# A change to a kernel

A Trainium2 kernel in raw Bass. Each change is traced through the code before it is run; then its result is given, and at the end why.

## The inputs

From the reference program:

~~~python
D_MODEL = 2048
BATCH = 1
SEQ = 512
DEPTH = 1
DEC_BATCH = 8
DEC_SEQ = 1
PAST_LEN = 1024
PAGE_SIZE = 128
MIX_WIDTH = D_MODEL
HEAD_DIM = 128
SB_HEADS = (MIX_WIDTH // 2) // HEAD_DIM
CM_DIM = 128
CM_HEADS = (MIX_WIDTH - SB_HEADS * HEAD_DIM) // CM_DIM
SB_W = SB_HEADS * HEAD_DIM
CM_W = CM_HEADS * CM_DIM
IN_W = 3 * SB_W + 2 * CM_W
CHUNK = 128
Q_BLOCK = 128
D_FF = ((8 * D_MODEL // 3 + 255) // 256) * 256
PLE_DIM = 256
EPS = 1e-6
SB_SCALE = 1.0 / math.sqrt(HEAD_DIM)
SB_BIAS_MIN = 2.0
SB_BIAS_MAX = 8.0
kernel_name = "hymba_stickbreak_chunkmlp_decode_step"
_drawn_inputs = setup_inputs
def setup_inputs(seed: int = 0) -> dict:
    key = jax.random.key(seed)
    ks = jax.random.split(key, 32)
    n_pages = PAST_LEN // PAGE_SIZE
    n_used = DEC_BATCH * n_pages
    n_phys = n_used + max(1, n_used // 4)
    def nrm(k, shape, s):
        return jax.random.normal(k, shape, jnp.float32) * s
    def gain(k, shape):
        return 1.0 + 0.1 * jax.random.normal(k, shape, jnp.float32)
    page_table = jax.random.permutation(ks[4], n_phys)[:n_used].reshape(DEC_BATCH, n_pages).astype(jnp.int32)
    sb_bias = (-jnp.linspace(SB_BIAS_MIN, SB_BIAS_MAX, SB_HEADS, dtype=jnp.float32)[None, :]
               + nrm(ks[25], (DEPTH, SB_HEADS), 0.1))
    return {
        "x_prompt": nrm(ks[0], (BATCH, SEQ, D_MODEL), 1.0),
        "x_sample": nrm(ks[1], (DEC_BATCH, DEC_SEQ, D_MODEL), 1.0),
        "cache_k": nrm(ks[2], (DEPTH, n_phys, PAGE_SIZE, SB_HEADS, HEAD_DIM), 1.0),
        "cache_v": nrm(ks[3], (DEPTH, n_phys, PAGE_SIZE, SB_HEADS, HEAD_DIM), 1.0),
        "page_table": page_table,
        "p_prompt": nrm(ks[5], (DEPTH, BATCH, SEQ, PLE_DIM), 1.0),
        "p_sample": nrm(ks[6], (DEPTH, DEC_BATCH, DEC_SEQ, PLE_DIM), 1.0),
        "g_mix": gain(ks[7], (DEPTH, D_MODEL)),
        "w_in": nrm(ks[8], (DEPTH, D_MODEL, IN_W), D_MODEL ** -0.5),
        "g_q": gain(ks[9], (DEPTH, HEAD_DIM)),
        "g_k": gain(ks[10], (DEPTH, HEAD_DIM)),
        "sb_bias": sb_bias,
        "sgu_ln_g": gain(ks[11], (DEPTH, CM_HEADS, CM_DIM)),
        "sgu_ln_b": nrm(ks[12], (DEPTH, CM_HEADS, CM_DIM), 0.02),
        "w_s": nrm(ks[13], (DEPTH, CM_HEADS, CHUNK, CHUNK), CHUNK ** -0.5),
        "b_s": gain(ks[14], (DEPTH, CM_HEADS, CHUNK)),
        "g_out_sb": gain(ks[15], (DEPTH, SB_W)),
        "g_out_cm": gain(ks[16], (DEPTH, CM_W)),
        "w_out": nrm(ks[17], (DEPTH, MIX_WIDTH, D_MODEL), MIX_WIDTH ** -0.5),
        "g_ffn": gain(ks[18], (DEPTH, D_MODEL)),
        "w_gate": nrm(ks[19], (DEPTH, D_MODEL, D_FF), D_MODEL ** -0.5),
        "w_up": nrm(ks[20], (DEPTH, D_MODEL, D_FF), D_MODEL ** -0.5),
        "w_down": nrm(ks[21], (DEPTH, D_FF, D_MODEL), D_FF ** -0.5),
        "g_ple": gain(ks[22], (DEPTH, D_MODEL)),
        "w_ple_gate": nrm(ks[23], (DEPTH, D_MODEL, D_MODEL), D_MODEL ** -0.5),
        "w_ple_proj": nrm(ks[24], (DEPTH, PLE_DIM, D_MODEL), PLE_DIM ** -0.5),
    }
def setup_inputs(seed=0):
    import zlib
    import numpy as np
    out = dict(_drawn_inputs(seed))
    spreads = {}
    factors = {'sgu_ln_b': 2.908, 'g_ple': 4.359}
    for name, (base, spread) in spreads.items():
        noise = np.random.default_rng([zlib.crc32(name.encode()), seed]).standard_normal(out[name].shape)
        drawn = base * np.exp(spread * noise) if base else spread * noise
        out[name] = __import__('jax').numpy.asarray(drawn.astype(out[name].dtype))
    for name, factor in factors.items():
        out[name] = (out[name] * factor).astype(out[name].dtype)
    return out
~~~

## The kernel

This version passes the check below. Parts that the changes do not touch are left out, as marked.

~~~python
from contextlib import ExitStack
import concourse.bass as bass
from concourse import mybir
F32 = mybir.dt.float32
F32R = mybir.dt.float32r
I32 = mybir.dt.int32
ALU = mybir.AluOpType
ACT = mybir.ActivationFunctionType
P = 128
D_MODEL = 2048
PROMPT = 512
SAMPLES = 8
TOK = PROMPT + SAMPLES
HALF = TOK // 2
HEADS = 8
PAGES = 8
# ... lines 17 to 20 left out
KT = D_MODEL // P
SLOTS = 16
FFN_GROUP = 4
FFN_CHUNKS = D_FF // P // FFN_GROUP
U_MLP = HEADS
# ... lines 26 to 29 left out
U_LOOP = U_FFN + 2 * FFN_GROUP
CHUNK_UNITS = 3 * FFN_GROUP
U_LAST_DOWN = U_LOOP + CHUNK_UNITS * (FFN_CHUNKS - 1)
U_PROJ = U_LAST_DOWN + FFN_GROUP
U_GATE = U_PROJ + 2
# ... lines 35 to 43 left out
def tiles_before(u):
# ... lines 45 to 53 left out
    if u <= U_PROJ:
        return T_LAST_DOWN + 4 * (u - U_LAST_DOWN)
# ... lines 56 to 62 stand in the diff
K_PER = 3
N_PAGES = SAMPLES * PAGES
# ... lines 65 to 68 left out
OFF = {0: 512, 1: 1024, 2: 896}
CELLS = 1280
def k_pages(period):
    if period < K_PERIOD:
        return range(0)
    first = K_PER * (period - K_PERIOD)
    return range(min(first, N_PAGES), min(first + K_PER, N_PAGES))
def build(nc, w_units, x_t, p_t, cache_k, cache_v, page_table, g_mix, g_out, g_ffn, g_ple, g_q, g_k,
          ln_g, ln_b, w_s_t, b_s, sb_bias, w_s00, y_t, k_t, v_t, chunk_v_t):
    q_rows_dram = nc.dram_tensor("q_rows_dram", (SAMPLES, HEADS * P), F32, kind="Internal").ap()
    with ExitStack() as ctx:
        def sb(name, shape, dt=F32, where=ctx):
            return where.enter_context(nc.sbuf_tensor(name, shape, dt))
        def sem(name):
            return ctx.enter_context(nc.semaphore(name))
        x_hi = sb("x_hi", [P, KT, TOK], F32R)
        x_lo = sb("x_lo", [P, KT, TOK], F32R)
        w_raw = sb("w_raw", [P, 2, SLOTS * P])
# ... lines 87 to 97 stand in the diff
            z_s = sb("z_s", [P, PAGES * HEADS], where=early)
            soft_s = sb("soft_s", [P, PAGES * HEADS], where=early)
            keep_s = sb("keep_s", [P, PAGES * HEADS], where=early)
# ... lines 101 to 106 stand in the diff
        with ExitStack() as late:
            proj = sb("proj", [P, KT, TOK], where=late)
        act_hi = sb("act_hi", [P, 2, FFN_GROUP, TOK], F32R)
        act_lo = sb("act_lo", [P, 2, FFN_GROUP, TOK], F32R)
        ones = sb("ones", [P, P])
        later = sb("later", [P, P])
# ... lines 113 to 115 left out
        one = sb("one", [P, 1])
        gain_mix = sb("gain_mix", [P, KT])
        gain_out = sb("gain_out", [P, KT])
        gain_ffn = sb("gain_ffn", [P, KT])
# ... lines 120 to 126 left out
        table = sb("table", [1, N_PAGES], I32)
        dot_pad = sb("dot_pad", [P, 1])
        a_s = sb("a_s", [P, 3, PAGES * HEADS])
        x_r = sb("x_r", [P, TOK])
        sq = sb("sq", [P, TOK])
# ... lines 132 to 146 left out
        h_sq = sb("h_sq", [P, 2, TOK])
        h_sum = sb("h_sum", [P, TOK])
# ... lines 149 to 153 left out
        mix_ps = ctx.enter_context(nc.psum_tensor("mix_ps", [P, 512], F32))
        def tile_ps(t):
            return out_ps[:, 2 * (t % 2):2 * (t % 2) + 2, 0:HALF]
        def halves(x):
# ... lines 158 to 169 stand in the diff
        p_in = sem("p_in")
# ... lines 171 to 174 left out
        hi_done = sem("hi_done")
        x_hi_done = sem("x_hi_done")
        sq_done = sem("sq_done")
        gelu_done = sem("gelu_done")
        ln_done = sem("ln_done")
        rstd_done = sem("rstd_done")
        root_done = sem("root_done")
# ... lines 182 to 188 left out
        lo_done = sem("lo_done")
        x_lo_done = sem("x_lo_done")
        sum_done = sem("sum_done")
        out_read = sem("out_read")
        norm_done = sem("norm_done")
# ... lines 194 to 197 left out
        r_done = sem("r_done")
        cm_done = sem("cm_done")
        k_used = sem("k_used")
# ... lines 201 to 208 left out
        act_done = sem("act_done")
# ... lines 210 to 215 stand in the diff
        sb_sum_done = sem("sb_sum_done")
        out_done = sem("out_done")
        x_sum_ready = sem("x_sum_ready")
        ms_ready = sem("ms_ready")
# ... lines 220 to 238 left out
        def reads_before(kind, u):
            return tok_jobs.index((kind, u))
        block = ctx.enter_context(nc.Block())
# ... lines 242 to 252 stand in the diff
                    if b:
                        sp.wait_ge(k_used, HEADS * j)
# ... lines 255 to 271 stand in the diff
                load_unit(u + 2)
                if u == K_PERIOD - 1:
# ... lines 274 to 280 stand in the diff
                    i = (u - U_KV - 2) // 2
                    sp.wait_ge(norm_done, 2 * HEADS + i + 1)
                    sp.dma_start(k_t[i], k_head[:, :]).then_inc(k_out, 16)
                    sp.wait_ge(out_read, U_KV + 2 * i + 2)
                    sp.dma_start(v_t[i], y[:, 1, :]).then_inc(v_out, 16)
                if u == U_KV + 2:
                    sp.wait_ge(cm_done, HEADS)
                    sp.dma_start(chunk_v_t, chunk_v[:, :, :]).then_inc(chunk_out, 16)
                if u == LAST_K[-1] + 3:
                    sp.wait_ge(z_s_done, SAMPLES)
                    sp.dma_start(h[:, 0:H_KEYS, :], x_t[:, 0:H_KEYS, :]).then_inc(h_in[0], 16)
                if u == REDUCE_END[-1] + 2:
                    sp.wait_ge(tok_read, reads_before("reduce", REDUCE_END[-1]) + 1)
                    sp.dma_start(h[:, H_KEYS:H_PAGES, :], x_t[:, H_KEYS:H_PAGES, :]).then_inc(h_in[1], 16)
                if u == U_OUT + 3:
                    sp.wait_ge(av_ready, HEADS)
                    sp.wait_ge(sb_sum_done, 1)
                    sp.dma_start(h[:, H_PAGES:KT, :], x_t[:, H_PAGES:KT, :]).then_inc(h_in[2], 16)
                if u == U_OUT_SB:
# ... lines 300 to 306 stand in the diff
                sp.wait_ge(h_final, KT + m + 1)
                sp.dma_start(y_t[:, m, :], h[:, m, :]).then_inc(y_out, 16)
            sp.wait_ge(y_out, 16 * KT)
            sp.wait_ge(k_out, 16 * HEADS)
            sp.wait_ge(v_out, 16 * HEADS)
            sp.wait_ge(chunk_out, 16)
        @block.gpsimd
        def _(pool):
            steps = [0]
            def chained(ins):
                steps[0] += 1
                ins.then_inc(pool_step, 1)
                pool.wait_ge(pool_step, steps[0])
# ... lines 320 to 326 left out
            chained(pool.affine_select(out=causal[:, :], in_=ones[:, :], compare_op=ALU.is_gt, fill=0.0,
# ... lines 328 to 348 stand in the diff
                        pool.wait_ge(q_rows_out, 16)
# ... lines 350 to 352 left out
                    pool.tensor_tensor(acc[:, :].rearrange("p (h d) -> p h d", h=HEADS), values, weights,
                                       ALU.mult).then_inc(v_used, 1)
# ... lines 355 to 364 stand in the diff
                if done is pool_step:
                    chained(ins)
                else:
                    ins.then_inc(done, 1)
                    pool.wait_ge(done, 1)
            jobs = [(LAST_K[j // PAGES] + 2 + j % PAGES * 0.25, "page", j) for j in range(N_PAGES)]
            jobs += [(U_MLP + 3.5 + 2 * i, "mlp", i) for i in range(HEADS)]
# ... lines 372 to 380 stand in the diff
                elif kind == "mlp":
# ... lines 382 to 387 left out
            for i in range(HEADS):
                add_squares(q[:, i, PROMPT:TOK], sb_r, slice(PROMPT, TOK),
# ... lines 390 to 396 stand in the diff
                             (bias[:, :], sb_bias.to_broadcast([P, HEADS])),
                             (w00[:, :], w_s00.to_broadcast([P, HEADS]))):
                act.dma_start(dst, src).then_inc(consts_in, 16)
            steps = [0]
            def chained(ins):
# ... lines 402 to 415 stand in the diff
                act.wait_ge(x_sum_ready, n + 1)
                act.activation(halves(dst), pair, ACT.Sqrt, bias=eps[:, 0:1], scale=1.0 / features)\
                    .then_inc(root_done, 1)
            def rstd(n):
                act.wait_ge(ms_ready, n + 1)
# ... lines 421 to 424 left out
            def square_head(n, src):
                if n:
                    act.wait_ge(norm_done, n)
                act.activation(sq[:, :], src, ACT.Square).then_inc(sq_done, 1)
            def soften(l, zz, done):
                chained(act.activation(l, zz, ACT.Abs))
                chained(act.activation(l, l, ACT.Exp, scale=-1.0))
                act.activation(l, l, ACT.Ln, bias=one[:, 0:1]).then_inc(done, 1)
            def square_residual(n, k):
# ... lines 434 to 458 stand in the diff
                    act.wait_ge(out_read, t + 1)
                    if i:
                        act.wait_ge(tok_read, reads_before("turn", U_MLP + 2 * i) + 1)
# ... lines 462 to 497 left out
                if u > U_OUT_SB:
                    for k in range(2 * (u - U_OUT_SB - 1), 2 * (u - U_OUT_SB)):
# ... lines 500 to 506 stand in the diff
                    root(2, HEADS * P, sb_r[:, :])
# ... lines 508 to 513 left out
                if u - 1 in SUM_END:
                    b = SUM_END.index(u - 1)
                    act.wait_ge(arg_s_done, b + 1)
                    if b >= 3:
                        act.wait_ge(v_used, PAGES * (b - 2))
                    act.activation(a_s[:, b % 3, :], z_s[:, :], ACT.Exp).then_inc(a_s_done, 1)
            act.wait_ge(out_done, T_FFN)
            for k in range(8, KT):
                if k >= KT - 2:
# ... lines 523 to 529 stand in the diff
                    root(3, D_MODEL, h_r[:, :])
                act.wait_ge(out_read, it * (2 * CHUNK_TILES) + (t + 1))
                act.activation(y_gate[:, :], y_gate[:, :], ACT.Silu).then_inc(silu_done, 1)
                split_w(u + 2, it, 16 * CHUNK_UNITS, 2 * CHUNK_TILES)
                act.wait_ge(act_done, it * (2 * FFN_GROUP) + (n + 1))
# ... lines 535 to 537 left out
            with act.Fori(0, (FFN_CHUNKS - 1) // 2) as it:
                for half in range(2):
                    u0 = U_LOOP + half * CHUNK_UNITS
# ... lines 541 to 545 left out
            for k in range(2):
                act.activation(x_hi[:, k, :], p_raw[:, k, :], ACT.Copy).then_inc(x_hi_done, 1)
            for g in range(FFN_GROUP):
                split_w(U_LAST_DOWN + g + 1)
                for k in range(4 * g, 4 * g + 4):
# ... lines 551 to 557 stand in the diff
            for k in range(2):
# ... lines 559 to 566 left out
        def _(dve):
            count = {}
            def chained(ins, done=vec_step):
                count[done.name] = count.get(done.name, 0) + 1
                ins.then_inc(done, 1)
                dve.wait_ge(done, count[done.name])
            def low_w(u, j, it=0):
                dve.wait_ge(hi_done, it * (4 * CHUNK_UNITS) + (2 * u + j + 1))
                cols = slice(j * 8 * P, (j + 1) * 8 * P)
                dve.tensor_tensor(w_lo[:, u % 2, cols], w_raw[:, u % 2, cols], w_hi[:, u % 2, cols],
                                  ALU.subtract).then_inc(lo_done, 1)
# ... lines 578 to 583 left out
            def add_square(n_sq, k, src, total):
                dve.wait_ge(sq_done, n_sq + k + 1)
                if k == 0:
                    chained(dve.tensor_copy(total, src), sum_done)
                else:
                    chained(dve.tensor_tensor(total, total, src, ALU.add), sum_done)
# ... lines 590 to 596 left out
            def take(t, dst, r):
                dve.wait_ge(out_done, t + 1)
                chained(dve.tensor_tensor(halves(dst), tile_ps(t), halves(r), ALU.mult), out_read)
            def score_page(j):
# ... lines 601 to 611 stand in the diff
                    dve.wait_ge(k_used, HEADS * (j + 1))
                    if b:
                        dve.wait_ge(a_s_done, b)
                    chained(dve.scalar_tensor_tensor(
                        out=z_s[:, :].rearrange("p (g h) -> p g h", h=HEADS),
                        in0=dot_s[:, :].rearrange("p (g h) -> p g h", h=HEADS), scalar=SCALE,
                        in1=bias[:, :].unsqueeze(1).to_broadcast([P, PAGES, HEADS]),
                        op0=ALU.mult, op1=ALU.add), z_s_done)
# ... lines 620 to 667 left out
            def take_turned(n):
                dve.wait_ge(turned, n + 1)
                chained(dve.tensor_copy(v_tok[:, :, :].rearrange("p c n -> p (c n)"), tok_ps[:, :]), tok_read)
            def out_tile(n, r):
                m = n % KT
                if n in (0, H_KEYS, H_PAGES):
                    dve.wait_ge(h_in[(0, H_KEYS, H_PAGES).index(n)], 16)
# ... lines 675 to 692 stand in the diff
                    take(t, y[:, t % 2, :], x_r[:, :])
                else:
                    out_tile(2 * (u - U_OUT) - 1, cm_r if u <= U_OUT_SB else sb_r)
                if u - 1 in REDUCE_END:
                    b = REDUCE_END.index(u - 1)
                    dve.wait_ge(o_s_ready, b + 1)
                    if u - 1 in SUM_END:
                        dve.wait_ge(later_s_ready, SUM_END.index(u - 1) + 1)
                    chained(dve.tensor_copy(q[:, :, PROMPT + b], tok_ps[:, P:P + HEADS]), tok_read)
# ... lines 702 to 709 stand in the diff
                        dve.wait_ge(q_rows_ready, 1)
# ... lines 711 to 716 stand in the diff
                            mix_ps[:, :].rearrange("p (c n) -> p c n", c=4),
                            b_mix[:, i, :].unsqueeze(1).to_broadcast([P, 4, P]), ALU.add), mix_read)
                        dve.wait_ge(gelu_done, 2 * i + 2)
# ... lines 720 to 725 stand in the diff
# ... lines 726 to 729 left out
                elif u <= U_KV:
# ... lines 731 to 733 left out
                    chained(dve.tensor_copy(chunk_v[:, i, :], vg[:, PROMPT:TOK]))
                    chained(dve.tensor_scalar(o_cm[:, i, PROMPT:TOK], vg[:, PROMPT:TOK], w00[:, i:i + 1],
# ... lines 736 to 741 stand in the diff
                    if u == U_OUT:
# ... lines 743 to 750 stand in the diff
                    if u > U_OUT + 1:
                        low_w(u + 1, 0)
                        low_w(u + 1, 1)
                if U_KV < u <= U_OUT + 1 and u % 2 == 1:
# ... lines 755 to 760 stand in the diff
                        low_w(u + 1, 1)
# ... lines 762 to 769 left out
                if u == SB_ROOT:
                    invert(2, sb_r[:, :])
                    for k in range(HEADS):
# ... lines 773 to 792 stand in the diff
            def gate_up(u, n, t, par, g, it=0):
# ... lines 794 to 833 left out
            for g in range(FFN_GROUP):
                for j in range(4):
                    k = 4 * g + j
                    if j < 2:
                        low_w(U_LAST_DOWN + g + 1, j)
# ... lines 839 to 845 stand in the diff
# ... lines 846 to 860 left out
        def _(pe):
            def block_products(u, blk, t, hi, lo, first, last):
                cols = slice(blk * P, (blk + 1) * P)
                terms = ((w_hi, hi), (w_hi, lo), (w_lo, hi))
                for n, (w, x) in enumerate(terms):
                    for a in range(2):
                        mm = pe.matmul(out_ps[:, 2 * (t % 2) + a, 0:HALF], w[:, u % 2, cols],
                                       x[:, a * HALF:(a + 1) * HALF],
# ... lines 869 to 879 stand in the diff
                    if b % per == 0 and t >= 2:
                        pe.wait_ge(out_read, it * (2 * CHUNK_TILES) + (t - 1))
                    if each:
                        each(b)
                    hi, lo = operand(b)
                    block_products(u, b, t, hi, lo, b % per == 0, b % per == per - 1)
# ... lines 886 to 891 left out
            def sum_features(n, x, ready, done, reader):
                pe.wait_ge(ready, done)
                wait_free(pair_free, reader)
                for a in range(2):
                    mm = pe.matmul(pair_ps[:, a, 0:HALF], ones[:, :], x[:, a * HALF:(a + 1) * HALF],
                                   start=True, stop=True)
                return mm
            def turn(n, src, u):
                pe.wait_ge(tok_read, reads_before("turn", u))
                for c in range(4):
# ... lines 902 to 907 stand in the diff
# ... lines 908 to 959 left out
            def sum_later_sample(b, u):
# ... lines 961 to 965 left out
                pe.matmul(tok_ps[:, 0:n], ones[:, :], soft_s[:, 0:n], start=False, stop=True,
# ... lines 967 to 980 stand in the diff
                    elif u <= U_KV:
# ... lines 982 to 984 left out
                    elif u <= U_OUT + 1 and u % 2 == 1:
# ... lines 986 to 992 stand in the diff
# ... lines 993 to 995 left out
# ... lines 996 to 1009 stand in the diff
                        mm = pe.transpose(pair_flat[0:SAMPLES, hd * P:(hd + 1) * P], q[:, hd, PROMPT:TOK],
                                          ident[:, :])
# ... lines 1012 to 1018 stand in the diff
# ... lines 1019 to 1025 left out
                if u == SB_ROOT - 1:
                    sum_features(2, sb_r, sb_sum_done, 1, (root_done, 3)).then_inc(x_sum_ready, 1)
# ... lines 1028 to 1044 stand in the diff
            pe.wait_ge(act_lo_done, FFN_GROUP * FFN_CHUNKS)
            for g in range(FFN_GROUP):
# ... lines 1047 to 1056 stand in the diff
           g_ple, w_ple_gate, w_ple_proj):
# ... lines 1058 to 1123 left out
~~~

## The check

Each version is built for the chip and then run in the instruction-level simulator with its race detector on. The run must end, and the outputs must be finite and agree with the reference within bounds. A version can fail by a data race, a semaphore race, a deadlock, NaN or inf, wrong values, a read of memory that it has not written, or a refusal by the build. The simulator fills memory that was never written with NaN and refuses most reads of bytes that still belong to an earlier tile.

## Change 1, to the kernel above

~~~diff
--- before.py
+++ after.py
@@ -56,7 +56,12 @@
     if u <= U_GATE:
         return T_PROJ + 8 * (u - U_PROJ)
     return T_GATE + u - U_GATE
-CONSTS = 12
+X_PIECES = [0, 2, 4, 8, 12, 16]
+POOL_SQUARES = 4
+X_SQUARES = KT - POOL_SQUARES
+POOL_LO = 3
+CONSTS = 11
+RING = 2
 CM_ROOT = U_OUT - 2
 SB_ROOT = U_OUT + 4
 K_PERIOD = 10
@@ -87,11 +92,11 @@
         w_hi = sb("w_hi", [P, 2, SLOTS * P], F32R)
         w_lo = sb("w_lo", [P, 2, SLOTS * P], F32R)
         with ExitStack() as early:
-            k_ring = sb("k_ring", [P, 2, HEADS * P], where=early)
+            k_ring = sb("k_ring", [P, RING, HEADS * P], where=early)
             q_rows = sb("q_rows", [P, HEADS * P], where=early)
             dot_s = sb("dot_s", [P, PAGES * HEADS], where=early)
             acc = sb("acc", [P, HEADS * P], where=early)
-            v_ring = sb("v_ring", [P, 2, HEADS * P], where=early)
+            v_ring = sb("v_ring", [P, RING, HEADS * P], where=early)
             sb("pad", [P, 32], where=early)
             keep = sb("keep", [P, CELLS], where=early)
             pool_sq = sb("pool_sq", [P, TOK], where=early)
@@ -101,6 +106,8 @@
             chunk_v = sb("chunk_v", [P, HEADS, SAMPLES], where=early)
         h = sb("h", [P, KT, TOK])
         H_KEYS, H_PAGES = 6, 12
+        with ExitStack() as first:
+            x_sq = sb("x_sq", [P, KT, TOK], where=first)
         with ExitStack() as early:
             q = sb("q", [P, HEADS, TOK], where=early)
             o_cm = sb("o_cm", [P, HEADS, TOK], where=early)
@@ -158,12 +165,14 @@
             return x.rearrange("p (a n) -> p a n", a=2)
         pair = pair_ps[:, :, 0:HALF]
         pair_flat = pair_ps[:, :, :].rearrange("p a n -> p (a n)")
-        x_in = [sem(f"x_in{i}") for i in range(4)]
+        x_in = [sem(f"x_in{i}") for i in range(len(X_PIECES) - 1)]
         w_in = [sem(f"w_in{i}") for i in range(2)]
+        w_in_first = sem("w_in_first")
+        gain_in = sem("gain_in")
         consts_in = sem("consts_in")
         table_in = sem("table_in")
-        k_in = [sem(f"k_in{i}") for i in range(2)]
-        v_in = [sem(f"v_in{i}") for i in range(2)]
+        k_in = [sem(f"k_in{i}") for i in range(RING)]
+        v_in = [sem(f"v_in{i}") for i in range(RING)]
         q_rows_out = sem("q_rows_out")
         q_rows_in = sem("q_rows_in")
         h_in = [sem(f"h_in{i}") for i in range(3)]
@@ -210,6 +219,8 @@
         act_lo_done = sem("act_lo_done")
         h_final = sem("h_final")
         built = sem("built")
+        pool_lo_done = sem("pool_lo_done")
+        pool_sum_done = sem("pool_sum_done")
         pool_step = sem("pool_step")
         v_used = sem("v_used")
         cm_sum_done = sem("cm_sum_done")
@@ -242,11 +253,15 @@
         @block.sync
         def _(sp):
             def load_unit(u):
-                if u >= 2:
-                    sp.wait_ge(lo_done, 2 * u - 2)
+                if u in (2, 3):
+                    sp.wait_ge(lo_done, 1)
+                    sp.wait_ge(pool_lo_done, (1, 3)[u - 2])
+                elif u > 3:
+                    sp.wait_ge(lo_done, 2 * u - 2 - POOL_LO)
                 sp.dma_start(w_raw[:, u % 2, :], w_units[u]).then_inc(w_in[u % 2], 16)
             def load_x(i):
-                sp.dma_start(h[:, 4 * i:4 * i + 4, :], x_t[:, 4 * i:4 * i + 4, :]).then_inc(x_in[i], 16)
+                tiles = slice(X_PIECES[i], X_PIECES[i + 1])
+                sp.dma_start(h[:, tiles, :], x_t[:, tiles, :]).then_inc(x_in[i], 16)
             def load_k(j):
                 b, pg = divmod(j, PAGES)
                 if pg == 0:
@@ -255,17 +270,20 @@
                     sp.dma_start(q_rows[:, :], q_rows_dram[b:b + 1, :].to_broadcast([P, HEADS * P]))\
                         .then_inc(q_rows_in, 16)
                 page = sp.value_load(table[0:1, j:j + 1], min_val=0, max_val=N_PHYS - 1)
-                if j >= 2:
-                    sp.wait_ge(k_used, HEADS * (j - 1))
-                sp.dma_start(k_ring[:, j % 2, :],
+                if j >= RING:
+                    sp.wait_ge(k_used, HEADS * (j - RING + 1))
+                sp.dma_start(k_ring[:, j % RING, :],
                              cache_k[bass.ds(page, 1), :, :].rearrange("a p n -> (a p) n"))\
-                    .then_inc(k_in[j % 2], 16)
-            sp.dma_start(table[:, :], page_table).then_inc(table_in, 16)
+                    .then_inc(k_in[j % RING], 16)
             load_x(0)
-            load_unit(0)
-            for i in range(1, 4):
+            half = SLOTS * P // 2
+            sp.dma_start(w_raw[:, 0, 0:half], w_units[0, :, 0:half]).then_inc(w_in_first, 16)
+            load_x(1)
+            sp.dma_start(w_raw[:, 0, half:], w_units[0, :, half:]).then_inc(w_in[0], 16)
+            for i in range(2, len(X_PIECES) - 1):
                 load_x(i)
             load_unit(1)
+            sp.dma_start(table[:, :], page_table).then_inc(table_in, 16)
             sp.wait_ge(table_in, 16)
             next_k = 0
             for u in range(U_FFN):
@@ -274,7 +292,7 @@
                     sp.wait_ge(pair_read, 1)
                     sp.dma_start(q_rows_dram, acc[0:SAMPLES, :]).then_inc(q_rows_out, 16)
                     sp.wait_ge(q_rows_out, 16)
-                while u >= K_PERIOD - 1 and next_k < min(N_PAGES, K_PER * (u + 1 - K_PERIOD) + 2):
+                while u >= K_PERIOD - 1 and next_k < min(N_PAGES, K_PER * (u + 1 - K_PERIOD) + RING):
                     load_k(next_k)
                     next_k += 1
                 if U_KV + 2 <= u <= U_OUT and u % 2 == 0:
@@ -300,7 +318,7 @@
                     sp.dma_start(p_raw[:, :, :], p_t).then_inc(p_in, 16)
             with sp.Fori((U_FFN + 2) // 2, UNITS // 2) as i:
                 for s in range(2):
-                    sp.wait_ge(lo_done, 4 * i + (2 * s - 2))
+                    sp.wait_ge(lo_done, 4 * i + (2 * s - 2 - POOL_LO))
                     sp.dma_start(w_raw[:, s, :], w_units[bass.ds(2 * i + s, 1), :, :]
                                  .rearrange("a p n -> (a p) n")).then_inc(w_in[s], 16)
             for m in range(KT):
@@ -328,21 +346,45 @@
                                        base=0, pattern=[[1, P]], channel_multiplier=-1))
             chained(pool.affine_select(out=ident[:, :], in_=ones[:, :], compare_op=ALU.is_equal,
                                        fill=0.0, base=0, pattern=[[-1, P]], channel_multiplier=1))
+            pool.memset(one[:, :], 1.0).then_inc(built, 1)
+            def low_w(u, j):
+                pool.wait_ge(hi_done, 2 * u + j + 1)
+                cols = slice(j * 8 * P, (j + 1) * 8 * P)
+                pool.tensor_tensor(w_lo[:, u, cols], w_raw[:, u, cols], w_hi[:, u, cols], ALU.subtract)\
+                    .then_inc(pool_lo_done, 1)
+            def square_input(k):
+                ins = pool.tensor_tensor(x_sq[:, k, :], h[:, k, :], h[:, k, :], ALU.mult)
+                chained(ins)
+                if k:
+                    ins = pool.tensor_tensor(x_sq[:, 0, :], x_sq[:, 0, :], x_sq[:, k, :], ALU.add)
+                    if k == POOL_SQUARES - 1:
+                        ins.then_inc(pool_sum_done, 1)
+                    else:
+                        chained(ins)
+            pool.wait_ge(x_in[0], 16)
+            square_input(0)
+            low_w(0, 1)
+            pool.wait_ge(x_in[1], 16)
+            square_input(1)
+            square_input(2)
+            low_w(1, 0)
+            low_w(1, 1)
+            square_input(3)
             pool.wait_ge(consts_in, CONSTS * 16)
             pool.affine_select(out=w_mix[:, :, :], in_=w_mix[:, :, :], compare_op=ALU.is_ge, fill=0.0,
                                base=0, pattern=[[0, HEADS], [1, P]], channel_multiplier=-1)\
                 .then_inc(built, 1)
             def load_v(j):
                 page = pool.value_load(table[0:1, j:j + 1], min_val=0, max_val=N_PHYS - 1)
-                if j >= 2:
-                    pool.wait_ge(v_used, j - 1)
-                pool.dma_start(v_ring[:, j % 2, :],
+                if j >= RING:
+                    pool.wait_ge(v_used, j - RING + 1)
+                pool.dma_start(v_ring[:, j % RING, :],
                                cache_v[bass.ds(page, 1), :, :].rearrange("a p n -> (a p) n"))\
-                    .then_inc(v_in[j % 2], 16)
+                    .then_inc(v_in[j % RING], 16)
             def add_page(j):
                 b, pg = divmod(j, PAGES)
-                pool.wait_ge(v_in[j % 2], 16 * (j // 2 + 1))
-                values = v_ring[:, j % 2, :].rearrange("p (h d) -> p h d", h=HEADS)
+                pool.wait_ge(v_in[j % RING], 16 * (j // RING + 1))
+                values = v_ring[:, j % RING, :].rearrange("p (h d) -> p h d", h=HEADS)
                 weights = a_s[:, b % 3, pg * HEADS:(pg + 1) * HEADS].unsqueeze(2).to_broadcast([P, HEADS, P])
                 if pg == 0:
                     if b == 0:
@@ -355,10 +397,10 @@
                 else:
                     chained(pool.tensor_tensor(values, values, weights, ALU.mult))
                     pool.wait_ge(v_used, j)
-                    pool.tensor_tensor(acc[:, :], acc[:, :], v_ring[:, j % 2, :], ALU.add)\
+                    pool.tensor_tensor(acc[:, :], acc[:, :], v_ring[:, j % RING, :], ALU.add)\
                         .then_inc(v_used, 1)
-                if j + 2 < N_PAGES:
-                    load_v(j + 2)
+                if j + RING < N_PAGES:
+                    load_v(j + RING)
             def add_squares(x, total, cols, done=pool_step):
                 chained(pool.tensor_tensor(pool_sq[:, cols], x, x, ALU.mult))
                 ins = pool.tensor_tensor(total[:, cols], total[:, cols], pool_sq[:, cols], ALU.add)
@@ -372,9 +414,9 @@
             jobs += [(U_KV + 3.7 + 2 * i, "attention", i) for i in range(HEADS)]
             pool.wait_ge(table_in, 16)
             pool.wait_ge(x_lo_done, KT)
-            pool.wait_ge(sq_done, KT)
-            load_v(0)
-            load_v(1)
+            pool.wait_ge(sq_done, X_SQUARES)
+            for j in range(RING):
+                load_v(j)
             for _, kind, i in sorted(jobs):
                 if kind == "page":
                     add_page(i)
@@ -390,7 +432,8 @@
                             sb_sum_done if i == HEADS - 1 else pool_step)
         @block.scalar
         def _(act):
-            for dst, src in ((gain_mix[:, :], g_mix), (gain_out[:, :], g_out), (gain_ffn[:, :], g_ffn),
+            act.dma_start(gain_mix[:, :], g_mix).then_inc(gain_in, 16)
+            for dst, src in ((gain_out[:, :], g_out), (gain_ffn[:, :], g_ffn),
                              (gain_ple[:, :], g_ple), (gain_q[:, :], g_q), (gain_k[:, :], g_k),
                              (lng[:, :], ln_g), (lnb[:, :], ln_b), (w_mix[:, :, :], w_s_t),
                              (b_mix[:, :, :], b_s.to_broadcast([P, HEADS, P])),
@@ -402,14 +445,15 @@
                 steps[0] += 1
                 ins.then_inc(act_step, 1)
                 act.wait_ge(act_step, steps[0])
+            def high_w(u, j):
+                cols = slice(j * 8 * P, (j + 1) * 8 * P)
+                act.activation(w_hi[:, u % 2, cols], w_raw[:, u % 2, cols], ACT.Copy).then_inc(hi_done, 1)
             def split_w(u, it=0, landed=0, tiles=0):
                 act.wait_ge(w_in[u % 2], it * landed + 16 * (u // 2 + 1))
                 if u >= 2:
                     act.wait_ge(out_done, it * tiles + tiles_before(u - 1))
                 for j in range(2):
-                    cols = slice(j * 8 * P, (j + 1) * 8 * P)
-                    act.activation(w_hi[:, u % 2, cols], w_raw[:, u % 2, cols], ACT.Copy)\
-                        .then_inc(hi_done, 1)
+                    high_w(u, j)
             def split(dst, src, gain):
                 act.activation(dst, src, ACT.Copy, scale=gain).then_inc(x_hi_done, 1)
             def root(n, features, dst):
@@ -434,25 +478,32 @@
                 if k >= 2:
                     act.wait_ge(sum_done, n + k - 1)
                 act.activation(h_sq[:, k % 2, :], h[:, k, :], ACT.Square).then_inc(sq_done, 1)
-            act.wait_ge(consts_in, CONSTS * 16)
-            act.wait_ge(built, 1)
+            act.wait_ge(gain_in, 16)
             for k in range(KT):
-                if k % 4 == 0:
-                    act.wait_ge(x_in[k // 4], 16)
+                if k in X_PIECES:
+                    act.wait_ge(x_in[X_PIECES.index(k)], 16)
                 split(x_hi[:, k, :], h[:, k, :], gain_mix[:, k:k + 1])
+                if k == 1:
+                    act.wait_ge(w_in_first, 16)
+                    high_w(0, 0)
                 if k == 3:
-                    split_w(0)
-                if k >= 2:
-                    act.wait_ge(sum_done, k - 1)
-                act.activation(y[:, k % 2, :], h[:, k, :], ACT.Square).then_inc(sq_done, 1)
+                    act.wait_ge(w_in[0], 16)
+                    high_w(0, 1)
             split_w(1)
+            for k in range(POOL_SQUARES, KT):
+                act.activation(x_sq[:, k, :], h[:, k, :], ACT.Square).then_inc(sq_done, 1)
+            split_w(2)
+            act.wait_ge(built, 2)
             root(0, D_MODEL, x_r[:, :])
             for u in range(1, U_FFN):
                 t = u - 1
                 if u <= U_MLP:
+                    if u == 2:
+                        split_w(u + 1)
                     act.wait_ge(out_read, t + 1)
                     square_head(t, y[:, t % 2, :])
-                    split_w(u + 1)
+                    if u > 2:
+                        split_w(u + 1)
                     rstd(t)
                 elif u <= U_KV and u % 2 == 1:
                     i = (u - U_MLP - 1) // 2
@@ -500,7 +551,7 @@
                         act.wait_ge(h_final, k + 1)
                         if k < 8:
                             split(x_hi[:, 8 + k, :], h[:, k, :], gain_ffn[:, k:k + 1])
-                        square_residual(KT, k)
+                        square_residual(1, k)
                 if u == CM_ROOT:
                     root(1, HEADS * P, cm_r[:, :])
                 if u == SB_ROOT:
@@ -523,7 +574,7 @@
                     act.wait_ge(h_final, k + 1)
                 split(x_hi[:, k - 8, :], h[:, k, :], gain_ffn[:, k:k + 1])
             for k in range(KT - 2, KT):
-                square_residual(KT, k)
+                square_residual(1, k)
             def gate_up(u, n, t, par, g, it=0):
                 split_w(u + 1, it, 16 * CHUNK_UNITS, 2 * CHUNK_TILES)
                 if u == U_FFN:
@@ -551,7 +602,7 @@
                     act.wait_ge(out_read, T_LAST_DOWN + k + 1)
                     if k >= 2:
                         split(x_hi[:, k, :], h[:, k, :], gain_ple[:, k:k + 1])
-                    square_residual(2 * KT, k)
+                    square_residual(1 + KT, k)
             split_w(U_PROJ + 1)
             split_w(U_GATE)
             act.wait_ge(out_done, T_GATE)
@@ -601,11 +652,11 @@
                 b, pg = divmod(j, PAGES)
                 if pg == 0:
                     dve.wait_ge(q_rows_in, 16 * (b + 1))
-                dve.wait_ge(k_in[j % 2], 16 * (j // 2 + 1))
+                dve.wait_ge(k_in[j % RING], 16 * (j // RING + 1))
                 for hd in range(HEADS):
                     cols = slice(hd * P, (hd + 1) * P)
                     at = pg * HEADS + hd
-                    dve.tensor_tensor_reduce(k_ring[:, j % 2, cols], k_ring[:, j % 2, cols],
+                    dve.tensor_tensor_reduce(k_ring[:, j % RING, cols], k_ring[:, j % RING, cols],
                                              q_rows[:, cols], 1.0, 0.0, ALU.mult, ALU.add,
                                              dot_s[:, at:at + 1]).then_inc(k_used, 1)
                 if pg == PAGES - 1:
@@ -675,18 +726,30 @@
                 take(T_OUT + n, sq[:, :], r[:, :])
                 chained(dve.tensor_tensor(h[:, m, :], h[:, m, :], sq[:, :], ALU.add),
                         h_final if n >= KT else vec_step)
-            dve.wait_ge(built, 1)
+            dve.wait_ge(gain_in, 16)
             for k in range(KT):
                 low_x(k, h[:, k, :], gain_mix[:, k:k + 1])
-                if k == 3:
+                if k == 1:
                     low_w(0, 0)
-                    low_w(0, 1)
-                add_square(0, k, y[:, k % 2, :], x_r[:, :])
-            low_w(1, 0)
-            low_w(1, 1)
+            dve.wait_ge(sq_done, X_SQUARES)
+            first, half = POOL_SQUARES, X_SQUARES // 2
+            while half:
+                chained(dve.tensor_tensor(x_sq[:, first:first + half, :], x_sq[:, first:first + half, :],
+                                          x_sq[:, first + half:first + 2 * half, :], ALU.add))
+                half = half // 2
+            chained(dve.tensor_tensor(x_r[:, :], x_sq[:, first, :], x_sq[:, first + 2, :], ALU.add))
+            dve.wait_ge(pool_sum_done, 1)
+            chained(dve.tensor_tensor(x_r[:, :], x_r[:, :], x_sq[:, 0, :], ALU.add), sum_done)
+            low_w(2, 0)
+            low_w(2, 1)
+            dve.wait_ge(built, 2)
             invert(0, x_r[:, :])
             for u in range(1, U_FFN):
                 t = u - 1
+                pages = list(k_pages(u))
+                def score_next():
+                    if pages:
+                        score_page(pages.pop(0))
                 if u <= U_OUT:
                     if t > U_KV and t % 2 == 1 and t > U_KV + 2:
                         dve.wait_ge(v_out, 16 * ((t - U_KV - 1) // 2))
@@ -702,8 +765,9 @@
                 if u - 1 in SUM_END:
                     weigh_sample(SUM_END.index(u - 1))
                 if u <= U_MLP:
-                    low_w(u + 1, 0)
-                    low_w(u + 1, 1)
+                    if u > 1:
+                        low_w(u + 1, 0)
+                        low_w(u + 1, 1)
                     normalise(t, q[:, t, :], y[:, t % 2, :], gain_q[:, 0:1])
                 elif u <= U_KV + 1 and u % 2 == 1:
                     if u == U_MLP + 1:
@@ -711,6 +775,7 @@
                         chained(dve.tensor_copy(acc[0:SAMPLES, :], pair_flat[0:SAMPLES, :]), pair_read)
                     else:
                         i = (u - U_MLP - 3) // 2
+                        score_next()
                         dve.wait_ge(mixed, i + 1)
                         chained(dve.tensor_tensor(
                             o_cm[:, i, 0:PROMPT].rearrange("p (c n) -> p c n", c=4),
@@ -720,6 +785,7 @@
                         chained(dve.tensor_tensor(o_cm[:, i, :], o_cm[:, i, :], ug[:, :], ALU.mult), cm_done)
                     low_w(u + 1, 0)
                     low_w(u + 1, 1)
+                    score_next()
                     if u < U_KV:
                         i = (u - U_MLP - 1) // 2
                         dve.wait_ge(mean_ready, i + 1)
@@ -736,6 +802,7 @@
                                               b_mix[:, i, 0:1], ALU.mult, ALU.add))
                     low_w(u + 1, 0)
                     low_w(u + 1, 1)
+                    score_next()
                     take_turned(i)
                 elif u <= U_OUT and u % 2 == 0:
                     i = (u - U_KV - 2) // 2
@@ -743,8 +810,10 @@
                         for k in range(HEADS):
                             low_x(HEADS + k, o_cm[:, k, :], gain_out[:, HEADS + k:HEADS + k + 1])
                     logits(i)
+                    score_next()
                     low_w(u + 1, 0)
                     low_w(u + 1, 1)
+                    score_next()
                     keep_head(i)
                     take_turned(HEADS + i)
                 else:
@@ -755,6 +824,7 @@
                     i = (u - U_KV - 1) // 2
                     if i:
                         exponents(i - 1)
+                        score_next()
                         mask_weights(i - 1)
                     if u > U_KV + 1:
                         low_w(u + 1, 0)
@@ -773,20 +843,20 @@
                         low_x(k, q[:, k, :], gain_out[:, k:k + 1])
                 if u in SUM_END:
                     keep_sample(SUM_END.index(u))
-                for j in k_pages(u):
-                    score_page(j)
+                while pages:
+                    score_next()
                 if u > U_OUT_SB:
                     for k in range(2 * (u - U_OUT_SB - 1), 2 * (u - U_OUT_SB)):
                         if k < 8:
                             low_x(8 + k, h[:, k, :], gain_ffn[:, k:k + 1])
-                        add_square(KT + 3 * HEADS, k, h_sq[:, k % 2, :], h_sum[:, :])
+                        add_square(X_SQUARES + 3 * HEADS, k, h_sq[:, k % 2, :], h_sum[:, :])
                 if u >= U_OUT:
                     out_tile(2 * (u - U_OUT), cm_r if u < U_OUT_SB else sb_r)
             out_tile(2 * KT - 1, sb_r)
             for k in range(8, KT):
                 low_x(k - 8, h[:, k, :], gain_ffn[:, k:k + 1])
             for k in range(KT - 2, KT):
-                add_square(KT + 3 * HEADS, k, h_sq[:, k % 2, :], h_sum[:, :])
+                add_square(X_SQUARES + 3 * HEADS, k, h_sq[:, k % 2, :], h_sum[:, :])
             def take_loop(t, dst, it):
                 dve.wait_ge(out_done, it * (2 * CHUNK_TILES) + (t + 1))
                 dve.tensor_tensor(halves(dst), tile_ps(t), halves(h_r[:, :]), ALU.mult).then_inc(out_read, 1)
@@ -839,7 +909,7 @@
                     down_tile(T_LAST_DOWN + k, k)
                     if k >= 2:
                         low_x(k, h[:, k, :], gain_ple[:, k:k + 1])
-                    add_square(2 * KT + 3 * HEADS, k, h_sq[:, k % 2, :], h_sum[:, :])
+                    add_square(X_SQUARES + 3 * HEADS + KT, k, h_sq[:, k % 2, :], h_sum[:, :])
             for m in range(KT):
                 if m % 8 < 2:
                     low_w(U_PROJ + 1 + m // 8, m % 8)
@@ -869,11 +939,14 @@
                                        start=first and n == 0, stop=last and n == len(terms) - 1)
                 if last:
                     mm.then_inc(out_done, 1)
-            def unit(u, blocks, tiles, operand, each=None, it=0, between=None):
+            def unit(u, tiles, operand, each=None, it=0, between=None):
                 per = SLOTS // tiles
                 for b in range(SLOTS):
-                    if b % 8 == 0:
-                        pe.wait_ge(lo_done, it * (4 * CHUNK_UNITS) + (2 * u + b // 8 + 1))
+                    if b % 8 == 0 and 0 < 2 * u + b // 8 <= POOL_LO:
+                        pe.wait_ge(pool_lo_done, 2 * u + b // 8)
+                    elif b % 8 == 0:
+                        past = POOL_LO if u else 0
+                        pe.wait_ge(lo_done, it * (4 * CHUNK_UNITS) + (2 * u + b // 8 + 1 - past))
                     if b == 8 and between:
                         between()
                     t = tiles_before(u) + b // per
@@ -902,6 +975,7 @@
                     mm = pe.transpose(tok_ps[:, c * P:(c + 1) * P], src[:, c * P:(c + 1) * P], ident[:, :])
                 mm.then_inc(turned, 1)
             def mix(i):
+                pe.wait_ge(built, 2)
                 pe.wait_ge(tok_read, reads_before("turn", U_MLP + 2 + 2 * i) + 1)
                 wait_free(mix_free, (mix_read, i + 1))
                 for c in range(4):
@@ -967,14 +1041,15 @@
                           skip_group_check=True).then_inc(later_s_ready, 1)
             def in_operand(b):
                 return x_hi[:, b, :], x_lo[:, b, :]
+            unit(0, 1, in_operand, each=lambda b: pe.wait_ge(x_lo_done, b + 1))
             pe.wait_ge(built, 1)
-            unit(0, None, 1, in_operand, each=lambda b: pe.wait_ge(x_lo_done, b + 1))
-            sum_features(0, x_r, sum_done, KT, (root_done, 1)).then_inc(x_sum_ready, 1)
             for u in range(1, U_FFN):
                 def between():
-                    if u <= U_MLP:
-                        n = u - 1
-                        sum_features(n, sq, sq_done, KT + n + 1, (ln_done, n + 1)).then_inc(ms_ready, 1)
+                    if u == 1:
+                        sum_features(0, x_r, sum_done, 1, (root_done, 1)).then_inc(x_sum_ready, 1)
+                    elif u <= U_MLP:
+                        n = u - 1 if u > 2 else 0
+                        sum_features(n, sq, sq_done, X_SQUARES + n + 1, (ln_done, n + 1)).then_inc(ms_ready, 1)
                     elif u < U_KV and u % 2 == 1:
                         i = (u - U_MLP - 1) // 2
                         sum_features(i, vg, gelu_done, 2 * i + 1, (centred, i + 1)).then_inc(mean_ready, 1)
@@ -986,7 +1061,7 @@
                         i = (u - U_KV - 1) // 2
                         if u < U_OUT:
                             n = 2 * HEADS + i
-                            sum_features(n, sq, sq_done, KT + n + 1, (ln_done, n + 1)).then_inc(ms_ready, 1)
+                            sum_features(n, sq, sq_done, X_SQUARES + n + 1, (ln_done, n + 1)).then_inc(ms_ready, 1)
                         if i:
                             attend(i - 1, u)
                     elif u <= U_OUT:
@@ -996,14 +1071,16 @@
                         if u == CM_ROOT:
                             sum_features(1, cm_r, cm_sum_done, 1, (root_done, 2)).then_inc(x_sum_ready, 1)
                 if u < U_OUT:
-                    unit(u, None, 1, in_operand, between=between)
+                    unit(u, 1, in_operand, between=between)
                 else:
                     slot0 = HEADS if u < U_OUT_SB else 0
                     n0 = KT if u < U_OUT_SB else KT + HEADS
-                    unit(u, None, 2, lambda b: in_operand(slot0 + b % 8), between=between,
+                    unit(u, 2, lambda b: in_operand(slot0 + b % 8), between=between,
                          each=(lambda b: pe.wait_ge(x_lo_done, n0 + b % 8 + 1))
                          if u in (U_OUT, U_OUT_SB) else None)
-                if u == U_MLP:
+                if u == 2:
+                    sum_features(1, sq, sq_done, X_SQUARES + 2, (ln_done, 2)).then_inc(ms_ready, 1)
+                elif u == U_MLP:
                     pe.wait_ge(norm_done, HEADS)
                     wait_free(pair_free, (pair_read, 1))
                     for hd in range(HEADS):
@@ -1012,7 +1089,7 @@
                     mm.then_inc(q_rows_ready, 1)
                 elif U_MLP < u < U_KV and u % 2 == 1:
                     n = HEADS + (u - U_MLP - 1) // 2
-                    sum_features(n, sq, sq_done, KT + n + 1, (ln_done, n + 1)).then_inc(ms_ready, 1)
+                    sum_features(n, sq, sq_done, X_SQUARES + n + 1, (ln_done, n + 1)).then_inc(ms_ready, 1)
                 elif U_MLP < u <= U_KV:
                     mix((u - U_MLP - 2) // 2)
                 elif U_KV < u < U_OUT and u % 2 == 1:
@@ -1028,17 +1105,17 @@
             def ffn_operand(b):
                 return in_operand((b + 8) % KT)
             for u in range(U_FFN, U_LOOP):
-                unit(u, None, 1, ffn_operand,
+                unit(u, 1, ffn_operand,
                      each=(lambda b: pe.wait_ge(x_lo_done, 2 * KT + b + 1)) if u == U_FFN else None)
                 if u == U_FFN:
-                    sum_features(3, h_sum, sum_done, 2 * KT, (root_done, 4)).then_inc(x_sum_ready, 1)
+                    sum_features(3, h_sum, sum_done, 1 + KT, (root_done, 4)).then_inc(x_sum_ready, 1)
             def down_unit(u, par, it=0):
-                unit(u, None, 4, lambda b: (act_hi[:, par, b % 4, :], act_lo[:, par, b % 4, :]), it=it)
+                unit(u, 4, lambda b: (act_hi[:, par, b % 4, :], act_lo[:, par, b % 4, :]), it=it)
             with pe.Fori(0, (FFN_CHUNKS - 1) // 2) as it:
                 for half in range(2):
                     u0 = U_LOOP + half * CHUNK_UNITS
                     for x in range(2 * FFN_GROUP):
-                        unit(u0 + x, None, 1, ffn_operand, it=it)
+                        unit(u0 + x, 1, ffn_operand, it=it)
                     pe.wait_ge(act_lo_done, it * (2 * FFN_GROUP) + FFN_GROUP * (1 + half))
                     for g in range(FFN_GROUP):
                         down_unit(u0 + 2 * FFN_GROUP + g, half, it)
@@ -1047,10 +1124,10 @@
                 down_unit(U_LAST_DOWN + g, (FFN_CHUNKS - 1) % 2)
             pe.wait_ge(x_lo_done, 3 * KT + 2)
             for s in range(2):
-                unit(U_PROJ + s, None, 8, lambda b: in_operand(b % 2))
-            sum_features(4, h_sum, sum_done, 3 * KT, (root_done, 5)).then_inc(x_sum_ready, 1)
+                unit(U_PROJ + s, 8, lambda b: in_operand(b % 2))
+            sum_features(4, h_sum, sum_done, 1 + 2 * KT, (root_done, 5)).then_inc(x_sum_ready, 1)
             for m in range(KT):
-                unit(U_GATE + m, None, 1, lambda b: in_operand((b + 2) % KT),
+                unit(U_GATE + m, 1, lambda b: in_operand((b + 2) % KT),
                      each=(lambda b: pe.wait_ge(x_lo_done, 3 * KT + 2 + b + 1)) if m == 0 else None)
 def kernel(x_prompt, x_sample, cache_k, cache_v, page_table, p_prompt, p_sample, g_mix, w_in, g_q, g_k,
            sb_bias, sgu_ln_g, sgu_ln_b, w_s, b_s, g_out_sb, g_out_cm, w_out, g_ffn, w_gate, w_up, w_down,
~~~

### Trace

1. The hunks in order.
- Constants: X_PIECES, POOL_SQUARES=4, X_SQUARES=12, POOL_LO=3, CONSTS 12 to 11, RING=2.
- k_ring and v_ring take RING. x_sq [P,16,520] F32 is added in a scope `first` that closes before q, o_cm and their neighbours are allocated.
- Semaphores: x_in becomes five; w_in_first, gain_in, pool_lo_done and pool_sum_done are new.
- sp: load_unit waits, load_x pieces, unit 0 in two halves, table load later, Fori wait minus POOL_LO.
- pool: memset of `one`, low_w for three halves, square_input, ring indices, sq_done wait of 12.
- act: gain_mix on gain_in, high_w, new prologue order, split_w(2) early, square_residual bases.
- dve: tree sum, low_w(2,*), score_next, new sq_done bases.
- pe: unit without `blocks`, pool_lo_done waits, sum_features moved, sum bases.

2. Constants DMA. The old tuple had 12 entries. gain_mix leaves, and gain_out, gain_ffn, gain_ple, gain_q, gain_k, lng, lnb, w_mix, b_mix, bias, w00 remain, which is 11. CONSTS=11 agrees.
Act formerly waited for consts_in in its prologue and now waits only for gain_in. Who protects gain_q, lng, bias and w00? Pool waits `consts_in, CONSTS * 16` and then increments built at w_mix. Act, DVE and PE wait `built, 2` or more.

3. Count of built. Where was `built` incremented before? Old act and dve waited built 1, and w_mix's affine_select increments built. Were there earlier increments in lines 320-326? The old pe also waited built 1, then used ones and ident, so a single increment at w_mix covered everything. New: memset of `one` gives 1, w_mix gives 2. The ones, causal and ident writes are chained before the memset. PE's built>=1 therefore covers ones and ident, and mix waits 2.
Are eps and `one` written in the omitted lines? eps stands there unseen. `one` may be memset twice, on one engine, with chained writes between. Act waits built 2 before root(0), which reads eps, so both are covered.

4. Unit 0 weights. sp issues half 0 onto w_in_first and half 1 onto w_in[0] (16). Unit 2 raises w_in[0] to 32, and split_w(2) waits 16*(1+1)=32. Unit 1 gives w_in[1]=16, which split_w(1) awaits. The loop's it*landed base is unchanged, since w_in[0] still gets 16 per unit.
Does high_w(0,1) at k=3 read half 1 only? Yes. Act increments hi_done in the order (0,0),(0,1),(1,0),(1,1),(2,*).

5. The low halves. DVE low_w(0,0) waits hi_done 1. Pool low_w(0,1) waits 2, low_w(1,0) waits 3, low_w(1,1) waits 4. w_lo[:, u, cols] with u of 0 or 1 is the right slot. lo_done reaches 1 after (0,0); low_w(2,0) gives 2 and (2,1) gives 3. The old count for (u,j) is 2u+j+1, and the new one is 2u+j+1-3: (2,0) is 5-3=2, which agrees.
PE for u=0, b=0: index 0, lo_done>=1 with past=0. For b=8: index 1, pool_lo_done>=1. u=1: 2 and 3. u=2, b=0: index 4, past=3, lo_done 2. Good.
it>0 only touches large u.

6. load_unit(2) overwrites w_raw slot 0. Its readers are low_w(0,0) (lo_done 1), low_w(0,1) (pool_lo 1) and the high_w calls, which precede through hi_done. load_unit(3) overwrites slot 1 and waits pool_lo 3. load_unit(4) waits lo_done 8-2-3=3, the end of unit 2. The Fori wait is 4i+2s-2 = 2u-2, minus 3. All agree.

7. w_hi and w_lo slot 0 are rewritten for unit 2 after PE finishes unit 0. split_w(2) waits out_done for tiles_before(1), which is 1. DVE low_w(2,*) waits hi_done 5, set after that out_done wait, so PE's reads of w_lo are finished. Pool's own write of w_lo (0,1) is ordered through PE.

8. Deadlock check for split_w(2), which precedes root(0). It needs unit 0 done by PE: x_lo_done 16 from DVE's low_x loop, w_lo(0,0) from DVE, and (0,1) from pool. DVE's low_x loop needs x_hi and the gain, and hi_done 1 for the low_w(0,0) inside it. Pool (0,1) needs x_in[0] and hi_done 2; act's hi_done 2 follows k=3, which needs X_PIECES index 2 at k=2, hence x_in[1]. The w_raw load of unit 2 needs pool_lo 1 and lo_done 1. No cycle.
Does PE unit 0 wait out_read? t=0<2, so no.

9. After unit 0, PE runs unit 1: lo halves by pool 2 and 3. Pool (1,0) waits hi_done 3, given by act split_w(1), whose w_in[1] has landed; tiles_before is not needed because u<2. At b==8, between() with u=1 calls sum_features(0, x_r, sum_done, 1, ...). sum_done>=1 comes from DVE's final add, which needs sq_done 12 (act's squares precede split_w(2)) and pool_sum_done. Pool's square_input(3) follows low_w(1,1), which needs only hi_done 4. No cycle.
Closure variable u: between is called at once, inside the iteration.

10. DVE then does low_w(2,0) before invert(0). It waits hi_done 5 from split_w(2), needing PE unit 0. This holds. Act waits built 2, which needs consts, then root(0) waits x_sum_ready 1 from PE in unit 1. DVE invert waits root_done. PE unit 1 ends at t=1, with no out_read wait.
PE unit 2: t=2 waits out_read>=1, from DVE take(0) in u=1 after invert. Its start needs lo_done 2, already given.

11. Loop u=1. Act waits out_read 1, square_head(0) gives sq_done 13, and u=1 performs no split_w (unit 2 is done). rstd(0) then waits ms_ready 1. PE at u=2 between(): n = 0 since u is not >2, so sum_features(0, sq, sq_done, 13, (ln_done,1)). PE reached it with lo_done 3. DVE at u=1: take(0) and normalise(0), without low_w. normalise waits on rstd, which PE unit 2 supplies mid-unit.
Act u=2: split_w(3) comes first and waits out_done tiles_before(2)=2, given. It then waits out_read 2 from DVE take(1), after normalise(0); square_head(1) waits norm_done 1. rstd(1) waits ms_ready 2.
DVE u=2: take(1), low_w(3,*) (hi_done present), normalise(1).
PE after unit 2: `sum_features(1, sq, sq_done, X_SQUARES + 2, (ln_done, 2))`. Unit 3 at b=8: n=2, sq_done 15, which needs act at u=3. That act trip waits out_read 3 (t=2, after normalise(1)), whose ms_ready 2 PE gave before unit 3. Unit 3 t=3 waits out_read 2 at b=0, also met. Good.

12. The meaning of ln_done. sum_features(n) for u=1 uses (root_done,1) and n=0 uses (ln_done,1). wait_free is in omitted lines and appears to wait for the previous reader, then record the new one. With PE order x_r, n=0, n=1, n=2, the sequence stays consistent. The n=1 sum waits ln_done 1 from act rstd(0), which is ahead. Good.

13. x_sq placement. `first` closes, then the `early` block beginning with q and o_cm reuses the bytes. x_sq is 16*520*4=33280 B; q and o_cm together are also 16*520*4=33280 B, an exact cover. Could anything further overlap x_sq? No. If other tensors start after h, they sit beyond it.
q's first writer is DVE normalise(0), after DVE's tree and after awaiting pool_sum_done, so x_sq is dead. o_cm comes later. Is the space freed to the same address the allocator gives q? q is early and is also DVE-written. Act and gelu writers come after out_read. No space growth follows.

14. Tree sum. first=4, half=6: 4..9 += 10..15. half=3: 4..6 += 7..9. half=1: 4 += 5. half=0 stops. x_r = x_sq[4] + x_sq[6]. Slot 6 holds its third, so the total covers 12 tiles. Pool's sum is tiles 0..3 in slot 0. square_input(k) is chained; the add for k=3 increments pool_sum_done. The previous x_sq[0] addition was chained. Pool reads h[:,3] after x_in[1], which covers tiles 2..3. Good.
Does DVE's sq_done 12 see act's writes? Yes, one increment each.

15. Sum counts. sum_done is now 1 after the prologue. `chained(..., sum_done)` counts per semaphore name: 1. square_residual(1,k) waits sum_done n+k-1 = k for k>=2, meaning prologue 1 plus k-1 adds, so slot k-2 is read. PE waits 1+KT and 1+2KT. Base 1+KT agrees for the second group. sq_done: 12, plus 24 heads, then 12+24+16 agrees.
square_head's `norm_done, n` guard is unchanged.

16. h is overwritten by sp for reloading at LAST_K+3, far later. y was formerly used by the squares and no longer is. k_ring, acc and v_ring sit in the first early scope, which shares bytes with proj only. Pool's load_v waits x_lo_done 16, as before, and sq_done 12.
table_in: sp waits for it, and pool also waits.

17. score_next. Pages per period number 3 and run in order. Is each page before the weigh or keep work? At u in SUM_END, keep_sample precedes `while pages`. Pages at period u may now finish a sample before keep_sample(b) or weigh_sample reads z_s. page 7 of sample b+1 overwrites z_s and waits a_s_done b. K_PERIOD=10: sample b's last page is 8b+7 at period 10+(8b+7)//3: 12, 15, 17, 20, 23, 25, 28, 31. SUM_END is unseen. If z_s for b+1 comes in period p, a_s_done b must come from exponents done by act at u-1 in SUM_END, produced by weigh_sample, which runs earlier in DVE program order in the same period. Early score_page in the period follows weigh_sample, as its position after the `u - 1 in SUM_END` line shows. keep_sample(b) at SUM_END feeds weigh one period later, so z_s b+1 at that period would have deadlocked already in the old order.
Act's a_s Exp is at the end of act's trip u, while DVE may now wait for it mid-trip, before mixing work. Act at trip u needs from DVE things such as out_read and the centred values of this same trip.

18. Is this cycle real? It needs a page with pg==7 and b>=1 in period u with u-1 in SUM_END for b-1. LAST_K gaps are 3, 2, 3, 3, 2, 3, 3. Sample b-1 ends at LAST_K; the soften and sum chain follows. REDUCE_END and SUM_END are unseen. If SUM_END = LAST_K + 1, then u = LAST_K+2 equals the next LAST_K for the gaps of two: 15 to 17 and 23 to 25. At u=17 page 23 closes sample 2 and waits a_s_done 2, which needs sample 1's Exp at the end of act's trip 17. Pages 21, 22 and 23 are the three of period 17.

19. U_MLP=8. With IN_W=3*8+2*8 = 40 units, U_KV=24. Trip 17 is odd and <=U_KV+1: score_next before `mixed`, score_next after low_w(u+1,*), and page 23 in the last `while pages`, at the trip's end as before. An odd trip below U_KV pops only two early. Trip 25 has pages 45, 46, 47, and 47 closes sample 5. At u=25=U_KV+1: branch `u <= U_KV + 1 and u % 2 == 1` pops two, then `U_KV < u` has i=0, so no pop, and 47 stays last. Trips with three early pops do not appear: even ones after U_KV pop two, and odd later ones (27 onward) go to the else branch and pop one inside `if i`.
The closing page is third in its period when 8b+7 mod 3 is 2, which covers 23 and 47. The others have larger gaps and so an earlier Exp. Page 15 is first in period 15, with sample 0's Exp at trip 14. Page 39 is first in 23, with sample 3's from LAST_K 20 at 22. No cycle.

20. k_used feedback: sp loads k pages up to K_PER*(u+1-10)+2 at trip u after load_unit(u+2). DVE at trip u needs pages up to 3(u-9)-1, and sp trip u-1 loads to 3(u-10)+2 = 3(u-9)-1, exclusive, so the last page comes in sp trip u. sp trip u first waits load_unit(u+2): lo_done 2(u+2)-2-3, the end of low_w(u+1,1). The third page is popped after that low_w on all paths; the first two have indices below the bound. Load of page j waits k_used of j-2.
At trip 27 onward (odd), one page is popped at exponents before `low_w(u+1)`, which is the first. Even trips above U_KV pop one before and one after low_w. Fine.
Does sp trip u-1 have other waits that need DVE trip u? `out_read, U_KV + 2i + 2` and norm_done stand after its load_k calls, at even u. In sp trip u=26 the v wait is out_read 26, DVE take(25) in trip 26, before its pages. norm_done 2*HEADS+1 is from the previous odd trip. cm_done 8 at trip 26 comes in DVE trip 25. Good.
At REDUCE_END+2, tok_read is awaited from DVE's trip REDUCE_END+1. Fine.

21. Other readers of pages: q_rows_in for a new sample is awaited in score_page. load_k(8b) waits `k_used, HEADS * j` before overwriting q_rows, meaning all earlier pages are done. Page 48 starts period 26; sp waits for page 47, at the end of DVE trip 25, no cycle. When a sample's first page is second in its period (page 16, period 15: pages 15, 16, 17), load_k(16) waits page 15 done, which is popped first. Page 32 is third in period 17+3=20, after 31 is popped post-low_w. Load_k(17) sits in sp trip 15, after load_unit(17), whose low_w(16,1) comes before the second pop only if page 16 has no need of it. Page 16 is below 3(15-9)-1=17, and so is loaded in sp trip 14. But load_k(16) waits k_used for page 15, which DVE pops first in trip 15, while sp trip 14 blocks. DVE's low_w(16,*) needs w_raw unit 16, loaded in sp trip 14 before load_k. The second pop follows. Good. Page 40 (second of period 23) behaves the same, as low_w(24) needs sp trip 22's load.
On trip 20 (even, <=U_KV), DVE pops one after low_w and the rest at the end. Trips 26+ even: page 56 is third of period 25+... (56//3=18, period 28), after 55, at the end. Sound.

22. The added Pool tensor_tensor ops have F32/F32R operands in SBUF only, and both dtype mixes already ran on DVE. The Pool low_w writes are unchained but signalled. Pool memset of `one` is signalled by built. The Act ACT.Copy with a gain needs no eps. The x_sq tree reads of the later levels start after chained adds. DVE in-place tree inputs and outputs are disjoint or identical.

23. Weighing. Every count shift closes with real numbers. The riskiest access is q over x_sq, closed by `dve.wait_ge(pool_sum_done, 1)` ahead of normalise(0). The second is the early page scoring, where the closing pages stay behind their Exp. Omitted lines (SUM_END, eps memset, wait_free) leave some doubt. The forecast is a pass.

Verdict before the run: it passes the check (chance of passing: 77 in 100).

### Result

The version passed the check.

## Why change 1 passed

A near version failed with a data race:

~~~text
RaceCondition: Single-core race (core 0)
WRITE(q) without proper synchronization with prior op WRITE(v_ring) that updates v_in0 to 16, but this WRITE only waited on v_in0 >= 0. The prior op is SDMA packets on SWDGE queue 0 (qPoolDynamic) engines 0,1,2,3,4,5,6,7,8,9,10,11,12,13,14,15 (#0 on engine 0).
Prior Instruction I-1314 :  PL DMACopy out=[dt.float32@v_ring_set:[[4096, 128], [1, 1024]], R64[Pool_bcreg0_lo:Pool_bcreg0_hi]] in=[dt.float32@cache_v_set:R[Pool_tmp_1312][[1024, 128], [1, 1024]], R64[Pool_bcreg0_lo:Pool_bcreg0_hi]] queue=qPoolDynamic mode=Copy oob_is_err=True cce_op=AluOpType.bypass single_packet=False ant_dge_precooked=False  update:S[v_in0]+=16
[cut]
~~~

From that version to this one (the hunks that bear on the fault; 10 others are left out):

~~~diff
--- before.py
+++ after.py
@@ -62,5 +62,5 @@
 POOL_LO = 3
 CONSTS = 11
-RING = 4
+RING = 2
 CM_ROOT = U_OUT - 2
 SB_ROOT = U_OUT + 4
@@ -92,10 +92,11 @@
         w_hi = sb("w_hi", [P, 2, SLOTS * P], F32R)
         w_lo = sb("w_lo", [P, 2, SLOTS * P], F32R)
-        H_ROWS, H_SCRATCH = 7, 11
         with ExitStack() as early:
-            sb("first_tiles", [P, H_ROWS, TOK], where=early)
+            k_ring = sb("k_ring", [P, RING, HEADS * P], where=early)
             q_rows = sb("q_rows", [P, HEADS * P], where=early)
+            dot_s = sb("dot_s", [P, PAGES * HEADS], where=early)
             acc = sb("acc", [P, HEADS * P], where=early)
-            dot_s = sb("dot_s", [P, PAGES * HEADS], where=early)
+            v_ring = sb("v_ring", [P, RING, HEADS * P], where=early)
+            sb("pad", [P, 32], where=early)
             keep = sb("keep", [P, CELLS], where=early)
             pool_sq = sb("pool_sq", [P, TOK], where=early)
@@ -110,9 +114,4 @@
         with ExitStack() as late:
             proj = sb("proj", [P, KT, TOK], where=late)
-        with ExitStack() as early:
-            x_sq = sb("x_sq", [P, KT, TOK], where=early)
-        with ExitStack() as early:
-            k_ring = sb("k_ring", [P, RING, HEADS * P], where=early)
-            v_ring = sb("v_ring", [P, RING, HEADS * P], where=early)
         act_hi = sb("act_hi", [P, 2, FFN_GROUP, TOK], F32R)
         act_lo = sb("act_lo", [P, 2, FFN_GROUP, TOK], F32R)
@@ -415,5 +414,6 @@
             jobs += [(U_KV + 3.7 + 2 * i, "attention", i) for i in range(HEADS)]
             pool.wait_ge(table_in, 16)
-            pool.wait_ge(r_done, 1)
+            pool.wait_ge(x_lo_done, KT)
+            pool.wait_ge(sq_done, X_SQUARES)
             for j in range(RING):
                 load_v(j)
~~~

The weakest place is shared bytes. Tensors in a closed `ExitStack` scope give their space to the next ones. In the passing version `k_ring` and `v_ring` sit in the early scope that `h` reuses. `v_ring` starts 16640 bytes in, exactly at input tile 8, and ends at 24832, inside tile 11. Page loads therefore must follow the last reads of those tiles, by the splits, `low_x` and the squares. `pool.wait_ge(x_lo_done, KT)` and `pool.wait_ge(sq_done, X_SQUARES)` order them before `load_v(0)`.

The near version allocates the rings after `proj`, from the same start as `q`. With RING = 4, `k_ring` takes 16384 bytes and `q` takes 16640, so slot 0 of `v_ring` covers the last 256 bytes of `q` (head 7, the last 64 tokens). Pool needs only `r_done` 1 there, so the page DMA can run while DVE still writes `q`. The message names both tensors and `v_in0`, whose first increment comes from `load_v(0)`; head 7's write by `normalise` is the likely partner. No DVE wait on `v_in0` precedes it. Here `q` and the rings share no bytes.

The rule, a DMA's write and an engine's write of the same bytes need an ordering wait, comes from the message; the overlap comes from the code. The near version on a chip: not run.

The trace in hindsight. The forecast was right. Steps 4 to 15 decided it by semaphore counts, but the ring placement was missed. Step 16 is false: "shares bytes with proj only"; the first early scope shares bytes with `h`, and `proj` lies after `h`. Step 13 is false: "Could anything further overlap x_sq? No"; `proj`, and `act_hi` plus `act_lo` (33280 bytes together), reuse its start. Step 8 is false: "X_PIECES index 2 at k=2"; the index is 1, as its own `x_in[1]` requires. Step 17 is off by one: the last page of sample b+1 waits for `a_s_done` b+1, as step 18 then uses it. Step 20 is false: "the end of low_w(u+1,1)"; `lo_done` 2(u+2)-2-3 = 2u-1 is the end of `low_w(u, 1)`, as step 6 has it for `load_unit(4)`, and step 21 repeats the slip with `low_w(16,1)` for `load_unit(17)`. The true wait is met earlier, so neither slip hides a deadlock. Steps 3, 12 and 18 leaned on left-out lines for `eps`, `wait_free` and `SUM_END`; the pass settles them for the simulator only.

To carry over. When a change moves or resizes tensors in closed allocation scopes, add up byte offsets to list every overlapping pair, then find the wait that orders the last use of one before the first write into the other.
